# A change to a kernel

A Trainium2 kernel in Tile. Each change is traced through the code before it is run; then its result is given, and at the end why.

## The inputs

From the reference program:

~~~python
D_MODEL = 1024
BATCH = 1
SEQ = 1024
DEPTH = 2
DEC_BATCH = 1
DEC_SEQ = 32
PAST_LEN = 256
CHUNK = 64
Q_BLOCK = 128
PLE_DIM = 256
D_FF = 4 * D_MODEL
MLA_HEADS = 8
MLA_NOPE = 64
MLA_ROPE = 32
MLA_V = 64
MLA_Q_LORA = 384
MLA_KV_LORA = 256
MLA_SCALE = (MLA_NOPE + MLA_ROPE) ** -0.5
RET_HEADS = 8
RET_DK = 32
RET_DV = 64
D_MIX = MLA_HEADS * MLA_V + RET_HEADS * RET_DV
ROPE_THETA = 10000.0
EPS = 1e-6
NEG = -1e30
IN_SPLITS = (MLA_Q_LORA, MLA_KV_LORA, MLA_ROPE, RET_HEADS * RET_DK, RET_HEADS * RET_DK,
             RET_HEADS * RET_DV, RET_HEADS * RET_DV)
D_IN = sum(IN_SPLITS)
kernel_name = "hybrid_mla_retention_streaming_step"
_drawn_inputs = setup_inputs
def setup_inputs(seed: int = 0) -> dict:
    key = jax.random.key(seed)
    ks = jax.random.split(key, 24)
    f32 = jnp.float32
    def nrm(k, shape, scale=1.0):
        return jax.random.normal(k, shape, f32) * scale
    def gain(k, shape):
        return 1.0 + 0.05 * jax.random.normal(k, shape, f32)
    return {
        'x_prompt': nrm(ks[0], (BATCH, SEQ, D_MODEL)),
        'x_sample': nrm(ks[1], (DEC_BATCH, DEC_SEQ, D_MODEL)),
        'cache_ckv': nrm(ks[2], (DEPTH, DEC_BATCH, PAST_LEN, MLA_KV_LORA)),
        'cache_krope': nrm(ks[3], (DEPTH, DEC_BATCH, PAST_LEN, MLA_ROPE)),
        'state_ret': nrm(ks[4], (DEPTH, DEC_BATCH, RET_HEADS, RET_DK, RET_DV)),
        'p_prompt': nrm(ks[5], (DEPTH, BATCH, SEQ, PLE_DIM)),
        'p_sample': nrm(ks[6], (DEPTH, DEC_BATCH, DEC_SEQ, PLE_DIM)),
        'norm_mix_w': gain(ks[7], (DEPTH, D_MODEL)),
        'w_in': nrm(ks[8], (DEPTH, D_MODEL, D_IN), D_MODEL ** -0.5),
        'q_norm_w': gain(ks[9], (DEPTH, MLA_Q_LORA)),
        'w_uq': nrm(ks[10], (DEPTH, MLA_Q_LORA, MLA_HEADS * (MLA_NOPE + MLA_ROPE)), MLA_Q_LORA ** -0.5),
        'kv_norm_w': gain(ks[11], (DEPTH, MLA_KV_LORA)),
        'w_ukv': nrm(ks[12], (DEPTH, MLA_KV_LORA, MLA_HEADS * (MLA_NOPE + MLA_V)), MLA_KV_LORA ** -0.5),
        'ret_gn_w': gain(ks[13], (DEPTH, RET_HEADS * RET_DV)),
        'w_out': nrm(ks[14], (DEPTH, D_MIX, D_MODEL), D_MIX ** -0.5),
        'norm_ffn_w': gain(ks[15], (DEPTH, D_MODEL)),
        'w_ff1': nrm(ks[16], (DEPTH, D_MODEL, D_FF), D_MODEL ** -0.5),
        'w_ff2': nrm(ks[17], (DEPTH, D_FF, D_MODEL), D_FF ** -0.5),
        'norm_ple_w': gain(ks[18], (DEPTH, D_MODEL)),
        'w_ple_gate': nrm(ks[19], (DEPTH, D_MODEL, D_MODEL), D_MODEL ** -0.5),
        'w_ple_proj': nrm(ks[20], (DEPTH, PLE_DIM, D_MODEL), PLE_DIM ** -0.5),
        'final_norm_w': gain(ks[21], (D_MODEL,)),
    }
def setup_inputs(seed=0):
    import zlib
    import numpy as np
    out = dict(_drawn_inputs(seed))
    spreads = {}
    factors = {'q_norm_w': 8.0, 'norm_ple_w': 7.07}
    for name, (base, spread) in spreads.items():
        noise = np.random.default_rng([zlib.crc32(name.encode()), seed]).standard_normal(out[name].shape)
        drawn = base * np.exp(spread * noise) if base else spread * noise
        out[name] = __import__('jax').numpy.asarray(drawn.astype(out[name].dtype))
    for name, factor in factors.items():
        out[name] = (out[name] * factor).astype(out[name].dtype)
    return out
~~~

## The kernel

This version passes the check below. Parts that the changes do not touch are left out, as marked.

~~~python
from contextlib import ExitStack
import numpy as np
import concourse.bass as bass
from concourse import mybir
from concourse._compat import with_exitstack
F32 = mybir.dt.float32
F32R = mybir.dt.float32r
I32 = mybir.dt.int32
AF = mybir.ActivationFunctionType
ALU = mybir.AluOpType
AX = mybir.AxisListType
PSUM = bass.MemoryType.PSUM
DRAM = bass.MemoryType.DRAM
DM, SEQ, DEC, PAST, DEPTH = 1024, 1024, 32, 256, 2
T = SEQ + DEC
# ... lines 16 to 22 stand in the diff
GR = [(0, 384), (384, 384), (768, 288)]
TOK = [0, 128, 256, 384, 512, 640, 768, 896, 928]
SHUF = list(range(16, 32)) + list(range(16))
ROWS = 46
C_ID, C_ONE, C_BM, C_HM, C_KRC, C_KRS, C_KD, C_GL, C_QD, C_NV = (
# ... lines 28 to 30 left out
def stream_plan():
    plan = [("rq", m, 1024) for m in range(2)] + [("rk", m, 1024) for m in range(2)]
    for pc in range(4):
# ... lines 34 to 47 stand in the diff
        plan.append(("pg", m, 1024))
    return plan
class Core:
    def __init__(self, ctx, tc, wflat):
        self.tc, self.nc, self.wflat = tc, tc.nc, wflat
        self.sb = ctx.enter_context(tc.tile_pool(name="sb", bufs=1))
        self.psp = ctx.enter_context(tc.tile_pool(name="psp", bufs=1, space=PSUM))
        self.dram = ctx.enter_context(tc.tile_pool(name="dram", bufs=1, space=DRAM))
        self.blocks, off = [], 0
        for _ in range(DEPTH):
            for kind, _, n in stream_plan():
                self.blocks.append((kind, n, off))
                off += 128 * n
        self.n_dma = self.n_split = self.n_taken = self.n_done = 0
# ... lines 62 to 67 stand in the diff
    def row(self, n, dt=F32, w=T):
        return self.sb.tile([128, w], dt, name=self.name(n), tag="row", bufs=ROWS)
    def rrow(self, n, w=T):
        return self.row(n, F32R, w)
    def pair(self, n):
        return self.rrow(n + "h"), self.rrow(n + "l")
# ... lines 74 to 80 stand in the diff
        return self.psp.tile([128, 2, 512], F32, name=self.name(n), tag="ps2", bufs=2)
    def load(self):
        if self.n_dma == len(self.blocks):
            return
        _, n, off = self.blocks[self.n_dma]
# ... lines 86 to 90 left out
    def cut(self):
# ... lines 92 to 94 left out
        hi, lo = self.rrow("wh", n), self.rrow("wl", n)
# ... lines 96 to 103 left out
    def take(self, kind):
        assert self.blocks[self.n_taken][0] == kind
        if self.n_split == self.n_taken:
            self.cut()
        self.n_taken += 1
        return self.hl.pop(self.n_taken - 1)
    def unit(self, ns):
        self.t += ns
        self.pump()
        while True:
            ready = [d for d in self.due if d[0] <= self.t]
            if not ready:
                return
            self.due = [d for d in self.due if d[0] > self.t]
            for d in ready:
                d[1]()
    def later(self, ns, fn):
        self.due.append((self.t + ns, fn))
    def flush(self):
        while self.due:
# ... lines 124 to 126 left out
        self.due.remove(d)
        d[1]()
# ... lines 129 to 137 stand in the diff
                i += 1
    def mul(self, out, a, b):
# ... lines 140 to 148 stand in the diff
            out=lo, in0=src, scalar=w, in1=hi.bitcast(F32), op0=ALU.mult, op1=ALU.subtract)
    def ssq(self, accs, g, src, first):
        gn = GR[g][1]
        if first:
            accs[g] = self.tmp("acc")
            self.nc.scalar.activation(out=accs[g][:, :gn], in_=src, func=AF.Square)
        else:
            q = self.tmp("sq")
            self.nc.scalar.activation(out=q[:, :gn], in_=src, func=AF.Square)
# ... lines 158 to 164 stand in the diff
                        op0=ALU.mult, op1=ALU.add)
        for _ in range(3):
# ... lines 167 to 173 stand in the diff
        def compact():
            ps = self.bank("cp")
            for j, t in enumerate(TOK[3 * g : 3 * g + 3]):
                nc.tensor.matmul(ps[:, j : j + 1], lhsT=acc[:, t - g0 : t - g0 + 128],
                                 rhs=self.ones[:, 0:1], start=True, stop=True)
            x = self.small("x")[:, :3]
            y = self.small("y")[:, :3] if r9 is None else r9[:, 3 * g : 3 * g + 3]
            nc.vector.tensor_scalar(out=x, in0=ps[:, :3], scalar1=1.0 / nfeat, scalar2=EPS,
                                    op0=ALU.mult, op1=ALU.add)
            self.rsqrt(y, x)
            d = self.tmp("dg")
            for j in range(3):
                nc.vector.tensor_scalar(out=d[:, 128 * j : 128 * j + 128], in0=self.ident,
                                        scalar1=y[:, j : j + 1], scalar2=None, op0=ALU.mult)
            self.later(d2, lambda: spread(d))
        def spread(d):
            ps = self.bank("bc")
            for o, i, n in [(0, 0, 128), (128, 128, 128), (256, 256, 128) if g < 2 else (256, 352, 32)]:
                nc.tensor.matmul(ps[:, o : o + n], lhsT=self.ones, rhs=d[:, i : i + n],
                                 start=True, stop=True)
            sink(g, ps[:, : GR[g][1]])
# ... lines 195 to 204 stand in the diff
class Encoder:
    def __init__(self, c, cs, io):
# ... lines 207 to 209 left out
        self.qd = [[c.dram.tile([128, T], F32, name=f"qd{h}_{s}") for s in range(2)] for h in range(HEADS)]
        self.md = [c.dram.tile([4, 128, T], F32, name=f"md{s}") for s in range(2)]
# ... lines 212 to 218 left out
        for g0, gn in GR:
            for k in range(8):
                nc.sync.dma_start(out=self.H[k][:, g0 : g0 + gn], in_=self.x[k][:, g0 : g0 + gn])
        self.A = [c.pair("a") for _ in range(8)]
# ... lines 223 to 225 left out
        for g, (g0, gn) in enumerate(GR):
# ... lines 227 to 242 left out
    def new_norm(self):
        self.bc = self.c.row("bc")
        self.nst = {}
        self.r9 = self.c.sb.tile([128, 9], F32, name=self.c.name("r9"), tag="r9", bufs=2)
    def keep_norm(self, g, ps):
        g0, gn = GR[g]
# ... lines 249 to 254 left out
    def split_next(self, k, g, gain):
        g0, gn = GR[g]
        hi, lo = self.A[k]
        self.c.wsplit(hi[:, g0 : g0 + gn], lo[:, g0 : g0 + gn], self.H[k][:, g0 : g0 + gn], gain)
    def ends(self, g, accs, gains, sink=None):
# ... lines 260 to 263 left out
    def project(self):
        c, nc, cs = self.c, self.nc, self.cs
        v, sc = nc.vector, nc.scalar
        A = self.A
# ... lines 268 to 271 left out
        for kind in ("rq", "rk"):
            rot[kind] = [c.row(kind) for _ in range(2)]
# ... lines 274 to 280 stand in the diff
                    a, b = c.tmp("ra")[:, :gn], c.tmp("rb")[:, :gn]
                    self.scaled(a, ps, g)
                    v.stream_shuffle(out=b, in_=a, mask=SHUF)
                    c.mul(b, b, rope_s[:, g0 : g0 + gn])
                    c.mul(a, a, rope_c[:, g0 : g0 + gn])
                    c.add(rot[kind][m][:, g0 : g0 + gn], a, b)
# ... lines 287 to 292 left out
        krt = c.sb.tile([128, 9, ROPE], F32, name=c.name("krt"), tag="krt", bufs=1)
        self.kry = c.sb.tile([128, 9, ROPE], F32, name=c.name("kry"), tag="kry", bufs=1)
        self.half9 = c.sb.tile([128, 9], F32, name=c.name("half9"), tag="half9", bufs=1)
        v.tensor_scalar(out=self.half9, in0=self.r9, scalar1=0.5, scalar2=None, op0=ALU.mult)
# ... lines 297 to 303 stand in the diff
                for ev in events.pop(u, []):
                    ev()
                u += 1
        assert not events
        self.A = None
        self.queries()
    def token_major(self, pc, rv, gs, gnw, krt=None):
        c, sc, v = self.c, self.nc.scalar, self.nc.vector
# ... lines 312 to 315 left out
        for t, tok in enumerate(TOK):
# ... lines 317 to 322 left out
            half = slice(512 * (t % 2) + 256 * (pc % 2), 512 * (t % 2) + 256 * (pc % 2) + 256)
# ... lines 324 to 336 left out
    def rope_key(self, krt):
        c, v, cs = self.c, self.nc.vector, self.cs
        cos = cs[:, C_KRC : C_KRC + 144].rearrange("p (t j) -> p t j", j=16)
        sin = cs[:, C_KRS : C_KRS + 144].rearrange("p (t j) -> p t j", j=16)
        x1, x2 = krt[:, :, 0:16], krt[:, :, 16:32]
        y = self.kry
        a, b = (c.tmp("k")[:, :144].rearrange("p (t j) -> p t j", j=16) for _ in range(2))
        c.mul(a, x1, cos)
        c.mul(b, x2, sin)
        v.tensor_tensor(out=y[:, :, 0:16], in0=a, in1=b, op=ALU.subtract)
        a, b = (c.tmp("k")[:, :144].rearrange("p (t j) -> p t j", j=16) for _ in range(2))
        c.mul(a, x1, sin)
        c.mul(b, x2, cos)
        c.add(y[:, :, 16:32], a, b)
        self.nc.sync.dma_start(out=self.kr_o[self.layer], in_=y)
        return
        yield
    def retention(self, rq, rk, rv, gs):
        c, nc, cs = self.c, self.nc, self.cs
        v, sc, te = nc.vector, nc.scalar, nc.tensor
        hm = cs[:, C_HM : C_HM + 4]
        bm = cs[:, C_BM : C_BM + 512]
        live = {}
        o = {}
        def state(smp):
            s = c.sb.tile([128, 2, 256], F32, name=c.name("st"), tag="st", bufs=2)
            if smp:
                raw = c.tmp("st0")[:, :128].rearrange("p (b e) -> p b e", b=2)
                nc.sync.dma_start(out=raw, in_=self.st0[self.layer])
                for hf in range(2):
                    c.mul(s[:, hf].rearrange("p (h e) -> p h e", e=64),
                          raw[:, hf].unsqueeze(1).to_broadcast([128, 4, 64]),
# ... lines 369 to 379 stand in the diff
                state(smp)
# ... lines 381 to 395 stand in the diff
            bd = live.pop("bd")
            ps = c.bank2()
# ... lines 398 to 403 stand in the diff
            dec = cs[:, C_KD + 8 * smp : C_KD + 8 * smp + 8]
# ... lines 405 to 427 stand in the diff
            for hf in range(2):
                gl = C_GL + 2 * smp + hf
                v.scalar_tensor_tensor(out=s[:, hf], in0=s[:, hf], scalar=cs[:, gl : gl + 1],
                                       in1=u[:, 256 * hf : 256 * hf + 256], op0=ALU.mult, op1=ALU.add)
            if t >= 7:
                nc.sync.dma_start(out=self.st_o[self.layer, smp], in_=s)
            if t % 2 == 0:
# ... lines 435 to 452 stand in the diff
            ps = c.bank()
            for k in range(4):
                te.transpose(ps[:, 128 * k : 128 * k + 128], oc[:, 128 * k : 128 * k + 128], c.ident)
            c.t += 440
            n, lo = (128, 0) if t < 8 else (32, 96)
            hl = c.rrow("rm", w=8 * n)
            three = [hl[:, 4 * n * s : 4 * n * s + 4 * n].rearrange("p (k n) -> p k n", n=n) for s in range(2)]
# ... lines 460 to 476 stand in the diff
        raw = [c.row("ckv") for _ in range(2)]
        self.CK = [c.pair("ck") for _ in range(2)]
        accs = {}
        def sink(g, ps):
            g0, gn = GR[g]
            for m in range(2):
                r = raw[m][:, g0 : g0 + gn]
                nc.vector.scalar_tensor_tensor(out=r, in0=r, scalar=self.nv(27 + m), in1=ps,
                                               op0=ALU.mult, op1=ALU.mult)
                c.split(self.CK[m][0][:, g0 : g0 + gn], self.CK[m][1][:, g0 : g0 + gn], r)
                if g == 2:
                    nc.sync.dma_start(out=self.ckv_o[self.layer, m], in_=raw[m])
# ... lines 489 to 495 stand in the diff
                r = raw[m][:, g0 : g0 + gn]
                self.scaled(r, ps, g)
                c.ssq(accs, g, r, m == 0)
                if m == 1:
                    c.norm(accs[g], g, KVL, sink)
                yield
    def latent_q(self):
        c, nc = self.c, self.nc
        self.Q = [c.pair("q") for _ in range(3)]
# ... lines 505 to 509 left out
        def sink(g, ps):
            g0, gn = GR[g]
            for e in range(2):
                c.mul(self.rot[e][:, g0 : g0 + gn], self.rot[e][:, g0 : g0 + gn], ps)
# ... lines 514 to 520 stand in the diff
                q = c.tmp("ql")[:, :gn]
                self.scaled(q, ps, g)
                c.ssq(accs, g, q, m == 0)
                c.wsplit(self.Q[m][0][:, g0 : g0 + gn], self.Q[m][1][:, g0 : g0 + gn], q, self.nv(24 + m))
                if m == 2:
                    self.qst[g] = c.norm(accs[g], g, QL, sink)
# ... lines 527 to 549 stand in the diff
        v, te = nc.vector, nc.tensor
        self.K = [c.pair("k") for _ in range(2)]
        ks = [c.rrow("ks", w=576) for _ in range(2)]
        self.KS = [(r[:, :288], r[:, 288:]) for r in ks]
        self.shared = [slice(64, 128), slice(0, 64)]
        self.own = [slice(0, 64), slice(64, 128)]
# ... lines 556 to 566 left out
        for b in range(3):
            ps = c.bank()
            for t in range(4 if b < 2 else 1):
                src = dup[:, 512 * b + 128 * t : 512 * b + 128 * t + 128] if b < 2 else dup8
# ... lines 571 to 580 left out
        c.split(cp[:, :512], cp[:, 512:], raw)
        self.CP = [(cp[:, 256 * k : 256 * k + 256], cp[:, 512 + 256 * k : 768 + 256 * k]) for k in range(2)]
    def keys(self, p):
        c = self.c
        w = self.ukv
        base = 512 + 256 * (p % 2)
# ... lines 587 to 606 stand in the diff
        w = self.ukv
        self.V = [c.pair("v") for _ in range(2)]
        self.VS = (c.rrow("vsh", w=768), c.rrow("vsl", w=768))
        def tile(ps, key):
            c.mm3(ps, [(*key(k), w[0][:, 256 * k : 256 * k + 256], w[1][:, 256 * k : 256 * k + 256])
                       for k in range(2)])
        for b in range(4):
            ps = c.bank()
            for i in range(2):
# ... lines 616 to 632 stand in the diff
        c.ahead = 2
        self.M = []
        items = []
        for h in range(HEADS):
            order = [0, 3, "s", 1, 2] if h < 7 else [0, 2, "s", 1, 3]
            items += [(h, j) for j in order]
        P, PT = {}, {}
        q = {}
        def load_q(h):
            if h < HEADS:
                q[h] = c.pair("qa")
                for s in range(2):
                    nc.gpsimd.dma_start(out=q[h][s], in_=self.qd[h][s])
        load_q(0)
# ... lines 647 to 653 stand in the diff
                    load_q(h + 1)
                    if h % 2 == 0:
                        if h:
                            if h == 4:
                                vw = self.ukv
                                self.ukv = c.take("ukv")
                            self.keys(h // 2)
                            if h == 4:
                                c.n_done += 1
                        if h == 6:
                            self.load_ret()
                self.K_cur = self.K[h % 2]
                if j == "s":
# ... lines 667 to 680 stand in the diff
        self.CK = self.CP = self.K = self.KS = self.V = self.VS = self.ukv = self.M = self.MR = self.PTS = None
        self.K_cur = None
    def load_ret(self):
        c, nc = self.c, self.nc
        self.MR = [c.pair("mr") for _ in range(4)]
# ... lines 686 to 688 left out
    def softmax(self, ps, rows, shape, n, masked):
# ... lines 690 to 693 left out
        nm, s, r = c.small("nm")[rows, 0:1], c.small("s")[rows, 0:1], c.small("r")[rows, 0:1]
        v.tensor_reduce(out=nm, in_=ps, axis=shape, op=ALU.max, negate=True)
        P = c.row("P", w=n) if n > 384 else c.tmp("P", n)
        o = P[rows, :n]
# ... lines 698 to 705 stand in the diff
        k = self.K[h % 2]
        n = 128 * (i + 1)
        nb = 1 if n <= 512 else 2
        w = n // nb
        ps = c.bank2("S")
        qs = [x[:, 128 * i : 128 * i + 128] for x in q]
# ... lines 712 to 716 left out
    def score_sample(self, h, q):
        c = self.c
        ps = c.bank2("S")
        c.mm3(ps[:, 0, :288], [(q[0][:, 928:1056], q[1][:, 928:1056], *self.KS[h % 2])])
        c.unit(370)
        return self.softmax(ps[96:128, 0, :288], slice(96, 128), AX.X, 288, None)
    def turn_weights(self, item, P):
# ... lines 724 to 729 stand in the diff
            ps = c.bank()
# ... lines 731 to 737 stand in the diff
        for b in range(j + 1):
            last = b == j
            ps = c.bank()
            o = 0
            for kb in (2 * b, 2 * b + 1):
                for qt in range(2):
                    if kb <= 2 * j + qt:
# ... lines 745 to 751 stand in the diff
    def weigh(self, item, PT):
        c = self.c
        h, j = item
        p, e = h // 2, h % 2
        s = self.own[e]
        vc = slice(128 * (p % 2), 128 * (p % 2) + 128)
        if len(self.M) == p:
            self.M.append(c.pair("m"))
        M = self.M[p]
        if j == "s":
            if h % 4 != 3:
                return
            pts = self.PTS.rearrange("p (s b n) -> p s b n", s=2, b=3)
            for p in (h // 2 - 1, h // 2):
                ps = c.bank()[:, :64]
                n = slice(64 * (p % 2), 64 * (p % 2) + 64)
                for b in range(3):
                    r = slice(0, 128) if b < 2 else slice(96, 128)
                    v = [x[r, 256 * b + 128 * (p % 2) : 256 * b + 128 * (p % 2) + 128] for x in self.VS]
# ... lines 771 to 777 stand in the diff
        for kb in range(2 * j + 2):
            v = [x[:, 256 * (kb % 4) : 256 * (kb % 4) + 256][:, vc] for x in self.V[kb // 4]]
            pt = PT[kb // 2]
            n = 256 if kb <= 2 * j else 128
# ... lines 782 to 788 stand in the diff
        self.H = [c.row("h") for _ in range(8)]
        for k in range(8):
            nc.sync.dma_start(out=self.H[k], in_=self.hd[k] if self.layer else self.x[k])
        self.new_norm()
# ... lines 793 to 799 stand in the diff
            h = self.H[m][:, g0 : g0 + gn]
            c.add(h, h, ps)
# ... lines 802 to 805 left out
    def eight(self, kind, one):
# ... lines 807 to 810 left out
        ws = [self.c.take(kind) for _ in range(2)]
        for g in range(3):
            for m in (6, 7):
                one(m, g, ws[m - 6])
    def ffn(self):
# ... lines 816 to 826 stand in the diff
                    r = c.tmp("r")[:, :gn]
                    s = c.tmp("s")[:, :gn]
# ... lines 829 to 866 stand in the diff
        for k in range(2):
            raw = c.row("praw")
            nc.sync.dma_start(out=raw, in_=self.p[self.layer, k])
            self.PP.append(c.pair("p"))
            c.wsplit(*self.PP[k], raw, 0.5)
    def ple(self):
        c, nc = self.c, self.nc
        bc, nst = self.bc, self.nst
        last = self.layer == DEPTH - 1
        accs, wp = {}, {}
# ... lines 877 to 883 stand in the diff
            z, u = c.tmp("z")[:, :gn], c.tmp("u")[:, :gn]
# ... lines 885 to 891 stand in the diff
            nc.vector.scalar_tensor_tensor(out=u, in0=z, scalar=1.0, in1=pj, op0=ALU.add, op1=ALU.mult)
            h = self.H[m][:, g0 : g0 + gn]
            c.add(h, h, u)
# ... lines 895 to 908 left out
        ws = [get(6), get(7)]
# ... lines 910 to 912 left out
        self.PP = None
    def finish(self, g, ps):
        c, nc = self.c, self.nc
        g0, gn = GR[g]
# ... lines 917 to 923 left out
def drive(gen):
    for _ in gen:
# ... lines 926 to 928 left out
def tile_encoder(ctx: ExitStack, tc, *aps):
    nc = tc.nc
# ... lines 931 to 937 stand in the diff
def blk(w):
    return w.reshape(-1, 128, w.shape[1]).transpose(1, 0, 2).reshape(128, -1)
def tables():
    f = np.float32
    pos = np.concatenate([np.arange(SEQ), PAST + np.arange(DEC)]).astype(f)
    half = ROPE // 2
# ... lines 944 to 963 left out
    own = (i[:, None] // 32 == np.arange(4)[None, :]).astype(float)
    cst[:, C_BM : C_BM + 512] = np.tile(np.repeat(own, 64, 1), (1, 2))
    cst[:, C_HM : C_HM + 4] = own
    tok = np.array(TOK)[:, None] + i[None, :]
# ... lines 968 to 971 left out
    for hf in range(2):
# ... lines 973 to 978 left out
def stream(i):
    out = []
    swap = np.r_[16:32, 0:16]
    for l in range(DEPTH):
# ... lines 983 to 985 left out
        for kind, x, n in stream_plan():
# ... lines 987 to 989 left out
            elif kind == "tm":
                pc, k0, nk, w = x
                b = blk(tm[128 * k0 : 128 * (k0 + nk), 256 * pc : 256 * pc + w])
            elif kind == "uq":
# ... lines 994 to 999 left out
                b = np.concatenate(b, 1)
            elif kind == "ukv":
                kv = w_ukv.reshape(KVL, HEADS, 128)
                vv = kv[:, 4 * x : 4 * x + 4, 64:].reshape(KVL, 256)
                kk = [kv[:, 4 * x + 2 * j : 4 * x + 2 * j + 2, :64].reshape(KVL, 128) for j in range(2)]
                b = np.concatenate([blk(vv), blk(kk[0]), blk(kk[1])], 1)
# ... lines 1006 to 1016 stand in the diff
def layout(i):
    both = lambda a, b: np.concatenate([a, b], -2)
# ... lines 1019 to 1035 left out
def unlay(r):
    y = r["y"].reshape(DM, T).T
    ckv = r["ckv_o"].reshape(DEPTH, KVL, T).transpose(0, 2, 1)
# ... lines 1039 to 1046 left out
    return tuple(np.ascontiguousarray(o) for o in out)
def kernel(**inputs):
# ... lines 1049 to 1053 left out
    aps = {k: nc.dram_tensor(k, a.shape, mybir.dt.from_np(a.dtype), kind="ExternalInput").ap()
           for k, a in arrays.items()}
    for k, shape in _OUTS.items():
        aps[k] = nc.dram_tensor(k, shape, F32, kind="ExternalOutput").ap()
# ... lines 1058 to 1061 left out
~~~

## The check

Each version is built for the chip and then run in the instruction-level simulator with its race detector on. The run must end, and the outputs must be finite and agree with the reference within bounds. A version can fail by a data race, a semaphore race, a deadlock, NaN or inf, wrong values, a read of memory that it has not written, or a refusal by the build. The simulator fills memory that was never written with NaN and refuses most reads of bytes that still belong to an earlier tile. Tile gives a tile its slot at its first write; tiles of one tag take their slots in the order in which the code first writes them, while other ready work may be reordered; a deadlock over slots is found when the kernel is built.

## Change 1, to the kernel above

~~~diff
--- before.py
+++ after.py
@@ -16,7 +16,8 @@
 HEADS, NOPE, ROPE, VD, QL, KVL = 8, 64, 32, 64, 384, 256
 RDK, RDV = 32, 64
 DFF, PLE = 4096, 256
-NCH = DFF // 256
+FCH = 512
+NCH, FT = DFF // FCH, FCH // 128
 SCALE = (NOPE + ROPE) ** -0.5
 EPS = 1e-6
 NEG = -1e30
@@ -34,14 +35,12 @@
         w = 256 if pc < 3 else 288
         ks = [4, 4] if pc < 3 else [3, 3, 2]
         plan += [("tm", (pc, sum(ks[:i]), n, w), n * w) for i, n in enumerate(ks)]
-    plan += [("ckv", m, 1024) for m in range(2)] + [("ql", m, 1024) for m in range(3)]
+    plan += [("ql", m, 1024) for m in range(3)] + [("ckv", m, 1024) for m in range(2)]
     plan += [("uq", b, 768) for b in range(4)] + [("ukv", b, 1024) for b in range(2)]
     plan += [("out", m, 1024) for m in range(8)]
-    plan += [("ff1", m, 1024) for m in range(2)]
     for c in range(NCH):
-        if c + 1 < NCH:
-            plan += [("ff1", 2 * c + 2 + m, 1024) for m in range(2)]
-        plan += [("ff2", (c, b), 1024) for b in range(2)]
+        plan += [("ff1", FT * c + m, 1024) for m in range(FT)]
+        plan += [("ff2", (c, b), 1024) for b in range(4)]
     for m in range(8):
         if m % 4 == 0:
             plan.append(("pp", m // 4, 1024))
@@ -62,6 +61,7 @@
         self.raw, self.hl = {}, {}
         self.ahead, self.n_raw = 4, 2
         self.t, self.due, self.uid = 0.0, [], 0
+        self.pend = []
     def name(self, n):
         self.uid += 1
         return f"{n}_{self.uid}"
@@ -74,7 +74,7 @@
     def tmp(self, n, w=384):
         return self.sb.tile([128, w], F32, name=self.name(n), tag="tmp", bufs=8)
     def small(self, n, w=8):
-        return self.sb.tile([128, w], F32, name=self.name(n), tag="small", bufs=32)
+        return self.sb.tile([128, w], F32, name=self.name(n), tag=f"small{w}", bufs=32 if w == 8 else 2)
     def bank(self, n="ps"):
         return self.psp.tile([128, 512], F32, name=self.name(n), tag="ps", bufs=4)
     def bank2(self, n="ps2"):
@@ -129,9 +129,20 @@
     def need(self, state):
         while not state["done"]:
             self.next_due()
+    def hold(self, out, fn):
+        self.pend.append((out.tensor.name, fn))
+    def tick(self, keep=0):
+        while len(self.pend) > keep:
+            self.pend.pop(0)[1]()
+    def settle(self, *aps):
+        names = {a.tensor.name for a in aps}
+        if any(p[0] in names for p in self.pend):
+            self.tick()
     def mm3(self, ps, terms, start=True, stop=True):
         n = 3 * len(terms)
         i = 0
+        if self.pend:
+            self.settle(*(a for term in terms for a in term))
         for lh, ll, rh, rl in terms:
             for a, b in ((lh, rh), (lh, rl), (ll, rh)):
                 self.nc.tensor.matmul(ps, lhsT=a, rhs=b, start=start and i == 0, stop=stop and i == n - 1)
@@ -140,9 +151,15 @@
         self.nc.vector.tensor_tensor(out=out, in0=a, in1=b, op=ALU.mult)
     def add(self, out, a, b):
         self.nc.vector.tensor_tensor(out=out, in0=a, in1=b, op=ALU.add)
-    def split(self, hi, lo, src):
+    def split(self, hi, lo, src, late=False):
         self.nc.scalar.copy(hi, src)
-        self.nc.vector.tensor_tensor(out=lo, in0=src, in1=hi.bitcast(F32), op=ALU.subtract)
+        def low():
+            self.nc.vector.tensor_tensor(out=lo, in0=src, in1=hi.bitcast(F32), op=ALU.subtract)
+        if late:
+            self.tick()
+            self.hold(lo, low)
+        else:
+            low()
     def wsplit(self, hi, lo, src, w):
         self.nc.scalar.activation(out=hi, in_=src, func=AF.Copy, scale=w)
         self.nc.vector.scalar_tensor_tensor(
@@ -158,7 +175,7 @@
             self.add(accs[g][:, :gn], accs[g][:, :gn], q[:, :gn])
     def rsqrt(self, y, x):
         v = self.nc.vector
-        t = self.small("nt")[:, : x.shape[1]]
+        t = self.small("nt", max(8, x.shape[1]))[:, : x.shape[1]]
         v.tensor_scalar(out=t.bitcast(I32), in0=x.bitcast(I32), scalar1=1, scalar2=None,
                         op0=ALU.logical_shift_right)
         v.tensor_scalar(out=y.bitcast(I32), in0=t.bitcast(I32), scalar1=-1, scalar2=0x5F3759DF,
@@ -167,7 +184,7 @@
             self.mul(t, y, y)
             v.scalar_tensor_tensor(out=t, in0=t, scalar=-0.5, in1=x, op0=ALU.mult, op1=ALU.mult)
             v.scalar_tensor_tensor(out=y, in0=t, scalar=1.5, in1=y, op0=ALU.add, op1=ALU.mult)
-    def norm(self, acc, g, nfeat, sink, r9=None, d1=1200, d2=2600):
+    def norm(self, acc, g, nfeat, sink, r9=None, d1=3600, d2=3600):
         nc = self.nc
         g0 = GR[g][0]
         state = {"done": False}
@@ -195,10 +212,10 @@
             state["done"] = True
         self.later(d1, compact)
         return state
-    def product(self, w, nk, a, g, evac, stride=128, off=0):
+    def product(self, w, nk, a, g, off=0):
         g0, gn = GR[g]
         ps = self.bank()[:, :gn]
-        cut = [slice(off + stride * k, off + stride * k + 128) for k in range(nk)]
+        cut = [slice(off + 128 * k, off + 128 * k + 128) for k in range(nk)]
         self.mm3(ps, [(w[0][:, cut[k]], w[1][:, cut[k]], a[k][0][:, g0 : g0 + gn], a[k][1][:, g0 : g0 + gn])
                       for k in range(nk)])
         return ps
@@ -274,7 +291,7 @@
             for m in range(2):
                 w = c.take(kind)
                 for g, (g0, gn) in enumerate(GR):
-                    ps = c.product(w, 8, A, g, None)
+                    ps = c.product(w, 8, A, g)
                     if g == 2:
                         c.n_done += 1
                     c.unit(24 * (gn / 2.4 + 3))
@@ -297,7 +314,7 @@
         events = self.retention(rot["rq"], rot["rk"], rv, gs)
         del rot, rv
         dense = [lambda: self.token_major(2, None, gs, gnw, krt), lambda: self.token_major(3, None, gs, gnw, krt),
-                 lambda: self.rope_key(krt), self.latent_kv, self.latent_q]
+                 lambda: self.rope_key(krt), self.latent_q, self.latent_kv]
         u = 0
         for gen in dense:
             for _ in gen():
@@ -369,11 +386,11 @@
                           hm.unsqueeze(2).to_broadcast([128, 4, 64]))
             else:
                 v.memset(s, 0.0)
-            live["s"] = s
+            live["s", smp] = s
         def table(smp):
             d = c.row("dec", w=1024)
             nc.sync.dma_start(out=d, in_=self.dtab[smp])
-            live["d"] = d
+            live["d", smp] = d
         def prep(t):
             smp = int(t == 8)
             if t in (0, 8):
@@ -381,15 +398,13 @@
                 table(smp)
             tok = TOK[t]
             bd = c.row("bd", w=1024)
-            for hf in range(2):
-                q = rq[hf][:, tok : tok + 128]
-                c.mul(bd[:, 512 * hf : 512 * hf + 512].rearrange("p (h n) -> p h n", n=128),
-                      q.unsqueeze(1).to_broadcast([128, 4, 128]),
-                      hm.unsqueeze(2).to_broadcast([128, 4, 128]))
             qd = c.tmp("qd")
             for hf in range(2):
                 off = C_QD + 256 * smp + 128 * hf
                 c.mul(qd[:, 128 * hf : 128 * hf + 128], rq[hf][:, tok : tok + 128], cs[:, off : off + 128])
+            for h in range(8):
+                sc.activation(out=bd[:, 128 * h : 128 * h + 128], in_=rq[h // 4][:, tok : tok + 128],
+                              func=AF.Copy, scale=hm[:, h % 4 : h % 4 + 1])
             live["bd"], live["qd", t] = bd, qd
         def scores(t):
             tok, smp = TOK[t], int(t == 8)
@@ -398,6 +413,7 @@
             kt = c.bank()
             for hf in range(2):
                 te.transpose(kt[:, 128 * hf : 128 * hf + 128], rk[hf][:, tok : tok + 128], c.ident)
+            for hf in range(2):
                 te.matmul(ps[:, hf], lhsT=rk[hf][:, tok : tok + 128], rhs=bd[:, 512 * hf : 512 * hf + 512],
                           start=True, stop=True)
             kd = c.tmp("kd")[:, :256]
@@ -405,23 +421,24 @@
             c.mul(kd.rearrange("p (h d) -> p h d", d=32), kt[:, :256].rearrange("p (h d) -> p h d", d=32),
                   dec.unsqueeze(2).to_broadcast([128, 8, 32]))
             am = c.row("am", w=1024)
-            c.mul(am.rearrange("p (b n) -> p b n", b=2), ps, live["d"].rearrange("p (b n) -> p b n", b=2))
+            for hf in range(2):
+                c.mul(am[:, 512 * hf : 512 * hf + 512], ps[:, hf], live["d", smp][:, 512 * hf : 512 * hf + 512])
             live["kd", t], live["am", t] = kd, am
             c.t += 2000
         def mix(t):
             smp = int(t == 8)
-            am, kd, qd, s = live.pop(("am", t)), live.pop(("kd", t)), live.pop(("qd", t)), live["s"]
+            am, kd, qd, s = live.pop(("am", t)), live.pop(("kd", t)), live.pop(("qd", t)), live["s", smp]
             vt = rv[t // 2][:, 512 * (t % 2) : 512 * (t % 2) + 512]
             po, ss = c.bank(), c.bank()
+            for hf in range(2):
+                te.matmul(ss[:, 256 * hf : 256 * hf + 256], lhsT=kd[:, 128 * hf : 128 * hf + 128],
+                          rhs=vt[:, 256 * hf : 256 * hf + 256], start=True, stop=True)
             for hf in range(2):
                 te.matmul(po[:, 256 * hf : 256 * hf + 256], lhsT=qd[:, 128 * hf : 128 * hf + 128], rhs=s[:, hf],
                           start=True, stop=False)
                 for h in range(4 * hf, 4 * hf + 4):
                     te.matmul(po[:, 64 * h : 64 * h + 64], lhsT=am[:, 128 * h : 128 * h + 128],
                               rhs=vt[:, 64 * h : 64 * h + 64], start=False, stop=h == 4 * hf + 3)
-            for hf in range(2):
-                te.matmul(ss[:, 256 * hf : 256 * hf + 256], lhsT=kd[:, 128 * hf : 128 * hf + 128],
-                          rhs=vt[:, 256 * hf : 256 * hf + 256], start=True, stop=True)
             c.t += 3600
             u = c.row("su", w=512)
             c.mul(u, ss, bm)
@@ -435,18 +452,23 @@
                 o[t // 2] = c.row("o", w=1024)
             oc = o[t // 2][:, 512 * (t % 2) : 512 * (t % 2) + 512]
             o3, p3 = oc.rearrange("p (h e) -> p h e", e=64), po.rearrange("p (h e) -> p h e", e=64)
-            mu, x, r = c.small("mu"), c.small("x"), c.small("r")
+            mu = c.small("mu")
             v.tensor_reduce(out=mu, in_=p3, axis=AX.X, op=ALU.add)
             v.tensor_scalar(out=mu, in0=mu, scalar1=-1.0 / 64, scalar2=None, op0=ALU.mult)
             c.add(o3, p3, mu.unsqueeze(2).to_broadcast([128, 8, 64]))
+        def spread(t):
+            oc = o[t // 2][:, 512 * (t % 2) : 512 * (t % 2) + 512]
             sq = c.row("osq", w=512)
             sc.activation(out=sq, in_=oc, func=AF.Square)
-            v.tensor_reduce(out=x, in_=sq.rearrange("p (h e) -> p h e", e=64), axis=AX.X, op=ALU.add)
+            v.tensor_reduce(out=self.var[:, t], in_=sq.rearrange("p (h e) -> p h e", e=64), axis=AX.X, op=ALU.add)
+        def roots(t0, n):
+            x = self.var[:, t0 : t0 + n].rearrange("p t h -> p (t h)")
             v.tensor_scalar(out=x, in0=x, scalar1=1.0 / 64, scalar2=EPS, op0=ALU.mult, op1=ALU.add)
-            c.rsqrt(r, x)
-            c.mul(o3, o3, r.unsqueeze(2).to_broadcast([128, 8, 64]))
+            c.rsqrt(self.rs[:, t0 : t0 + n].rearrange("p t h -> p (t h)"), x)
         def gate(t):
             half = slice(512 * (t % 2), 512 * (t % 2) + 512)
+            o3 = o[t // 2][:, half].rearrange("p (h e) -> p h e", e=64)
+            c.mul(o3, o3, self.rs[:, t].unsqueeze(2).to_broadcast([128, 8, 64]))
             c.mul(o[t // 2][:, half], o[t // 2][:, half], gs[t // 2][:, half])
         def turn(t):
             oc = o[t // 2][:, 512 * (t % 2) : 512 * (t % 2) + 512]
@@ -460,17 +482,28 @@
             c.split(three[0], three[1], ps.rearrange("p (k n) -> p k n", n=128)[:, :, lo:])
             tok = TOK[t] + lo
             for s in range(2):
-                nc.sync.dma_start(out=self.md[s].rearrange("k p t -> p k t")[:, :, tok : tok + n], in_=three[s].bitcast(F32))
+                nc.sync.dma_start(out=self.md[s].rearrange("k p t -> p k t")[:, :, tok : tok + n],
+                                  in_=three[s].bitcast(F32))
+        self.var = c.sb.tile([128, 9, 8], F32, name=c.name("var"), tag="var", bufs=1)
+        self.rs = c.sb.tile([128, 9, 8], F32, name=c.name("rs"), tag="rs", bufs=1)
         events = {}
+        def at(u, fn, *args):
+            events.setdefault(u, []).append(lambda: fn(*args))
         prep(0)
         for t in range(9):
-            at = [(2 * t, scores), (2 * t + 1, mix)]
+            at(2 * t, scores, t)
+            if t:
+                at(2 * t, spread, t - 1)
             if t < 8:
-                at.append((2 * t + 1, lambda i: prep(i + 1)))
-            g = max(10 + t, 2 * t + 2)
-            at += [(g, gate), (g + 1, turn)]
-            for u, fn in at:
-                events.setdefault(u, []).append(lambda fn=fn, t=t: fn(t))
+                at(2 * t + 1, prep, t + 1)
+            at(2 * t + 1, mix, t)
+        at(10, roots, 0, 4)
+        at(18, spread, 8)
+        at(18, roots, 4, 5)
+        for t in range(9):
+            u = 11 + 2 * t if t < 4 else 14 + t
+            at(u, gate, t)
+            at(u + 1, turn, t)
         return events
     def latent_kv(self):
         c, nc = self.c, self.nc
@@ -489,7 +522,7 @@
         for m in range(2):
             w = c.take("ckv")
             for g, (g0, gn) in enumerate(GR):
-                ps = c.product(w, 8, self.A, g, None)
+                ps = c.product(w, 8, self.A, g)
                 if g == 2:
                     c.n_done += 1
                 c.unit(24 * (gn / 2.4 + 3))
@@ -514,7 +547,7 @@
         for m in range(3):
             w = c.take("ql")
             for g, (g0, gn) in enumerate(GR):
-                ps = c.product(w, 8, self.A, g, None)
+                ps = c.product(w, 8, self.A, g)
                 if g == 2:
                     c.n_done += 1
                 c.unit(24 * (gn / 2.4 + 3))
@@ -527,23 +560,31 @@
                 yield
     def queries(self):
         c, nc = self.c, self.nc
+        qs = {}
+        def store(h):
+            for s, q in enumerate(qs.pop(h)):
+                nc.sync.dma_start(out=self.qd[h][s], in_=q.bitcast(F32))
         for h in range(HEADS):
             if h % 2 == 0:
                 w = c.take("uq")
             q = c.pair("qh")
             for g, (g0, gn) in enumerate(GR):
-                ps = c.product(w, 3, self.Q, g, None, off=384 * (h % 2))
+                ps = c.product(w, 3, self.Q, g, off=384 * (h % 2))
                 if h % 2 == 1 and g == 2:
                     c.n_done += 1
                 c.unit(9 * (gn / 2.4 + 3))
                 z = c.tmp("qz")[:, :gn]
                 c.need(self.qst[g])
                 c.mul(z, ps, self.rot[h % 2][:, g0 : g0 + gn])
-                c.split(q[0][:, g0 : g0 + gn], q[1][:, g0 : g0 + gn], z)
-            for s in range(2):
-                nc.sync.dma_start(out=self.qd[h][s], in_=q[s].bitcast(F32))
+                c.tick()
+                if g == 0 and h:
+                    store(h - 1)
+                c.split(q[0][:, g0 : g0 + gn], q[1][:, g0 : g0 + gn], z, late=True)
+            qs[h] = q
             if h == 1:
                 self.keys_begin()
+        c.tick()
+        store(HEADS - 1)
         self.Q = self.rot = None
     def keys_begin(self):
         c, nc = self.c, self.nc
@@ -587,20 +628,21 @@
         for g in range(4):
             gn = GR[g][1] if g < 3 else PAST
             if g < 3:
-                ps = c.product(w, 2, self.CK, g, None, off=base)
+                ps = c.product(w, 2, self.CK, g, off=base)
             else:
                 ps = c.bank()[:, :PAST]
                 c.mm3(ps, [(w[0][:, base + 128 * k : base + 128 * k + 128],
                             w[1][:, base + 128 * k : base + 128 * k + 128], *self.CP[k]) for k in range(2)])
+            c.tick()
             for e in range(2):
                 s = self.own[e]
                 if g < 2:
-                    c.split(*(k[s, GR[g][0] : GR[g][0] + gn] for k in self.K[e]), ps[s])
+                    c.split(*(k[s, GR[g][0] : GR[g][0] + gn] for k in self.K[e]), ps[s], late=True)
                 elif g == 2:
-                    c.split(*(k[s, 768:1024] for k in self.K[e]), ps[s, 0:256])
-                    c.split(*(k[s, 256:288] for k in self.KS[e]), ps[s, 256:288])
+                    c.split(*(k[s, 768:1024] for k in self.K[e]), ps[s, 0:256], late=True)
+                    c.split(*(k[s, 256:288] for k in self.KS[e]), ps[s, 256:288], late=True)
                 else:
-                    c.split(*(k[s, 0:256] for k in self.KS[e]), ps[s])
+                    c.split(*(k[s, 0:256] for k in self.KS[e]), ps[s], late=True)
             c.unit(6 * (gn / 2.4 + 3))
     def values(self):
         c = self.c
@@ -616,17 +658,18 @@
                 t = 256 * b + 128 * i
                 tile(ps[:, 256 * i : 256 * i + 256],
                      lambda k: (self.CK[k][0][:, t : t + 128], self.CK[k][1][:, t : t + 128]))
+            c.tick()
             o = 512 * (b % 2)
-            c.split(*(x[:, o : o + 512] for x in self.V[b // 2]), ps)
+            c.split(*(x[:, o : o + 512] for x in self.V[b // 2]), ps, late=True)
             c.unit(1300)
         ps = c.bank()
         for i in range(2):
             tile(ps[:, 256 * i : 256 * i + 256],
                  lambda k: tuple(x[:, 128 * i : 128 * i + 128] for x in self.CP[k]))
-        c.split(*(x[:, 0:512] for x in self.VS), ps)
+        c.split(*(x[:, 0:512] for x in self.VS), ps, late=True)
         ps = c.bank()
         tile(ps[:, :256], lambda k: tuple(x[:, 928:1056] for x in self.CK[k]))
-        c.split(*(x[:, 512:768] for x in self.VS), ps[:, :256])
+        c.split(*(x[:, 512:768] for x in self.VS), ps[:, :256], late=True)
         c.unit(2000)
     def attend(self):
         c, nc = self.c, self.nc
@@ -647,7 +690,7 @@
         self.ukv = c.take("ukv")
         self.keys(0)
         self.values()
-        for m, (h, j) in enumerate(items + [(None, None)] * 2):
+        for m, (h, j) in enumerate(items + [(None, None)] * 3):
             if h is not None:
                 if m % 5 == 0:
                     q.pop(h - 1, None)
@@ -667,14 +710,15 @@
                     P[m] = [self.score_sample(h, q[h])]
                 else:
                     P[m] = [self.score(h, 2 * j, q[h])]
-            if m >= 2:
-                self.weigh(items[m - 2], PT.pop(m - 2))
-                if m == 21:
+            if m >= 3:
+                self.weigh(items[m - 3], PT.pop(m - 3))
+                if m == 22:
                     self.values()
             if h is not None and j != "s":
                 P[m].append(self.score(h, 2 * j + 1, q[h]))
-            if 1 <= m <= len(items):
-                PT[m - 1] = self.turn_weights(items[m - 1], P.pop(m - 1))
+            if 2 <= m < len(items) + 2:
+                PT[m - 2] = self.turn_weights(items[m - 2], P.pop(m - 2))
+        c.tick()
         c.n_done += 1
         c.ahead = 4
         self.A = self.M + self.MR
@@ -698,8 +742,11 @@
         if len(ps.shape) == 3:
             o = o.rearrange("p (b n) -> p b n", b=ps.shape[1])
         nc.scalar.activation(out=o, in_=ps, func=AF.Exp, bias=nm, accum_out=s)
-        v.reciprocal(out=r, in_=s)
-        v.tensor_scalar(out=P[rows, :n], in0=P[rows, :n], scalar1=r, scalar2=None, op0=ALU.mult)
+        c.tick()
+        def normal():
+            v.reciprocal(out=r, in_=s)
+            v.tensor_scalar(out=P[rows, :n], in0=P[rows, :n], scalar1=r, scalar2=None, op0=ALU.mult)
+        c.hold(P, normal)
         return P
     def score(self, h, i, q):
         c = self.c
@@ -724,6 +771,7 @@
         c, nc = self.c, self.nc
         te = nc.tensor
         h, j = item
+        c.settle(*P)
         if j == "s":
             if h % 4 == 0:
                 self.PTS = c.rrow("pts", w=768)
@@ -731,7 +779,7 @@
             for b, o in enumerate((0, 128, 160)):
                 te.transpose(ps[:, 32 * b : 32 * b + 32], P[0][96:128, o : o + 128], c.ident[96:128, 96:128])
             to = self.PTS.rearrange("p (s b h n) -> p s b h n", s=2, b=3, h=4)
-            c.split(to[:, 0, :, h % 4], to[:, 1, :, h % 4], ps[:, :96].rearrange("p (b n) -> p b n", b=3))
+            c.split(to[:, 0, :, h % 4], to[:, 1, :, h % 4], ps[:, :96].rearrange("p (b n) -> p b n", b=3), late=True)
             c.unit(330)
             return None
         out = []
@@ -745,7 +793,7 @@
                         te.transpose(ps[:, o : o + 128], P[qt][:, 128 * kb : 128 * kb + 128], c.ident)
                         o += 128
             pt = c.rrow("pt", w=1024)
-            c.split(pt[:, :o], pt[:, 512 : 512 + o], ps[:, :o])
+            c.split(pt[:, :o], pt[:, 512 : 512 + o], ps[:, :o], late=True)
             out.append(pt)
             c.unit(o * 0.85)
         return out
@@ -771,7 +819,7 @@
                     c.mm3(ps, [(*v, pts[r, 0, b, n], pts[r, 1, b, n])], b == 0, b == 2)
                 for e in range(2):
                     c.split(*(x[self.own[e], 1024:1056] for x in self.M[p]),
-                            ps[self.own[e], 32 * e : 32 * e + 32])
+                            ps[self.own[e], 32 * e : 32 * e + 32], late=True)
                 c.unit(960)
             return
         ps = c.bank()[:, :256]
@@ -782,7 +830,7 @@
             o = 256 * (kb % 2)
             c.mm3(ps[:, 256 - n :], [(*v, pt[:, o : o + n], pt[:, 512 + o : 512 + o + n])],
                   kb == 0, kb == 2 * j + 1)
-        c.split(*(x[s, 256 * j : 256 * j + 256] for x in M), ps[s])
+        c.split(*(x[s, 256 * j : 256 * j + 256] for x in M), ps[s], late=True)
         c.unit((2 * j + 2) * 327)
     def out_proj(self):
         c, nc = self.c, self.nc
@@ -793,7 +841,7 @@
         accs = {}
         def one(m, g, w):
             g0, gn = GR[g]
-            ps = c.product(w, 8, self.A, g, None)
+            ps = c.product(w, 8, self.A, g)
             if g == 2:
                 c.n_done += 1
             c.unit(24 * (gn / 2.4 + 3))
@@ -816,11 +864,11 @@
         c, nc = self.c, self.nc
         accs, hid = {}, {}
         def first(i):
-            hid[i] = [c.pair("f") for _ in range(2)]
-            for m in range(2):
+            hid[0] = [c.pair("f") for _ in range(FT)]
+            for m in range(FT):
                 w = c.take("ff1")
                 for g, (g0, gn) in enumerate(GR):
-                    ps = c.product(w, 8, self.A, g, None)
+                    ps = c.product(w, 8, self.A, g)
                     if g == 2:
                         c.n_done += 1
                     c.unit(24 * (gn / 2.4 + 3))
@@ -829,38 +877,35 @@
                     nc.vector.scalar_tensor_tensor(out=r, in0=ps, scalar=0.0, in1=self.rms(g),
                                                    op0=ALU.max, op1=ALU.mult)
                     nc.scalar.activation(out=s, in_=r, func=AF.Square)
-                    c.split(hid[i][m][0][:, g0 : g0 + gn], hid[i][m][1][:, g0 : g0 + gn], s)
+                    c.split(hid[0][m][0][:, g0 : g0 + gn], hid[0][m][1][:, g0 : g0 + gn], s)
         def second(i, m, g, w):
             g0, gn = GR[g]
-            ps = c.product(w, 2, hid[i], g, None, off=256 * (m % 4))
-            c.unit(6 * (gn / 2.4 + 3))
+            ps = c.product(w, FT, hid[0], g, off=512 * (m % 2))
+            c.unit(3 * FT * (gn / 2.4 + 3))
             h = self.H[m][:, g0 : g0 + gn]
             c.add(h, h, ps)
             if i == NCH - 1:
                 self.split_next(m, g, self.nv(16 + m))
                 c.ssq(accs, g, h, m == 0)
-        first(0)
         for i in range(NCH):
-            if i + 1 < NCH:
-                first(i + 1)
-            if i == NCH - 1:
-                self.load_ple()
-            if i < NCH - 1:
-                for b in range(2):
-                    w = c.take("ff2")
-                    for m in range(4 * b, 4 * b + 4):
-                        for g in range(3):
-                            second(i, m, g, w)
-                    c.n_done += 1
-            else:
+            first(i)
+            last = i == NCH - 1
+            for b in range(2 if last else 4):
+                w = c.take("ff2")
+                for m in (2 * b, 2 * b + 1):
+                    for g in range(3):
+                        second(i, m, g, w)
+                c.n_done += 1
+            if last:
                 ws = [c.take("ff2") for _ in range(2)]
                 self.new_norm()
                 for g in range(3):
-                    for m in range(8):
-                        second(i, m, g, ws[m // 4])
+                    for m in range(4, 8):
+                        second(i, m, g, ws[m // 2 - 2])
                     self.nst[g] = c.norm(accs[g], g, DM, self.keep_norm, self.r9)
                 c.n_done += 2
-            hid.pop(i)
+        hid.pop(0)
+        self.load_ple()
     def load_ple(self):
         c, nc = self.c, self.nc
         self.PP = []
@@ -877,7 +922,7 @@
         nrm = {}
         def one(m, g, w):
             g0, gn = GR[g]
-            ps = c.product(w, 8, self.A, g, None)
+            ps = c.product(w, 8, self.A, g)
             if g == 2:
                 c.n_done += 1
             c.unit(24 * (gn / 2.4 + 3))
@@ -885,7 +930,7 @@
             c.need(nst[g])
             c.mul(z, ps, bc[:, g0 : g0 + gn])
             nc.scalar.activation(out=z, in_=z, func=AF.Tanh, scale=0.5)
-            pj = c.product(wp[m // 4], 2, self.PP, g, None, off=256 * (m % 4))
+            pj = c.product(wp[m // 4], 2, self.PP, g, off=256 * (m % 4))
             if g == 2 and m % 4 == 3:
                 c.n_done += 1
             c.unit(6 * (gn / 2.4 + 3))
@@ -931,7 +976,7 @@
     io = dict(zip(_IO, aps))
     c = Core(ctx, tc, io.pop("w"))
     cs = c.sb.tile([128, NC], F32, name="cs")
-    with tc.manual_schedule():
+    with tc.manual_schedule(engines={mybir.EngineType.SP, mybir.EngineType.Pool}):
         nc.sync.dma_start(out=cs, in_=io.pop("cst"))
         c.ident, c.ones = cs[:, C_ID : C_ID + 128], cs[:, C_ONE : C_ONE + 128]
         Encoder(c, cs, io).run()
@@ -1006,11 +1051,12 @@
             elif kind in ("out", "ff1", "pg"):
                 src = {"out": "w_out", "ff1": "w_ff1", "pg": "w_ple_gate"}[kind]
                 b = blk(i[src][l][:, 128 * x : 128 * x + 128])
+            elif kind == "ff2":
+                src = i["w_ff2"][l][FCH * x[0] : FCH * x[0] + FCH]
+                b = np.concatenate([blk(src[:, 128 * m : 128 * m + 128]) for m in (2 * x[1], 2 * x[1] + 1)], 1)
             else:
-                rows, first = ((slice(256 * x[0], 256 * x[0] + 256), 4 * x[1]) if kind == "ff2"
-                               else (slice(0, 256), 4 * x))
-                src = i["w_ff2" if kind == "ff2" else "w_ple_proj"][l][rows]
-                b = np.concatenate([blk(src[:, 128 * m : 128 * m + 128]) for m in range(first, first + 4)], 1)
+                src = i["w_ple_proj"][l]
+                b = np.concatenate([blk(src[:, 128 * m : 128 * m + 128]) for m in range(4 * x, 4 * x + 4)], 1)
             assert b.shape == (128, n), (kind, x, b.shape, n)
             out.append(b.ravel())
     return np.concatenate(out)
~~~

### Trace

1. Hunks in order.
- Constants and plan: `FCH = 512`, so `NCH, FT` = 8, 4; `ql` before `ckv`; four `ff1` then four `ff2` per chunk.
- `Core`: `pend`, `hold`/`tick`/`settle`, `split(late=True)`; `small` tags keyed by width; norm delays 3600/3600; `product` loses two arguments.
- `project`: `latent_q` before `latent_kv`.
- Retention: `live` keyed by `smp`, `bd` made on ScalarE, `ss` before `po`, new `spread`/`roots`, tiles `var`, `rs`, new event times.
- `queries`: delayed stores. `keys`, `values`, `weigh`, `turn_weights`: late splits. `attend`: lag 3 instead of 2. `softmax`: normalisation held.
- `ffn`: one `hid` of four pairs, `load_ple` last. `manual_schedule` names SP and Pool only. `stream` repacks `ff2`.

2. Stream against plan. An `ff2` block takes 512 rows; `blk` of 128 columns is 512 wide, two columns blocks give 1024, matching n. The reader uses `off=512 * (m % 2)`, four k-steps of 128: m=5 reads 512..1023. For b=0, m is 0,1; b=3, m is 6,7. In the last chunk `ws[m // 2 - 2]` gives index 0 for 4,5 and 1 for 6,7. `pp` keeps 256 columns per m. Indices agree.

3. Can a held low half be read before it is emitted? `split` copies hi, ticks the old entry, then holds; `softmax` also ticks before holding, so at most one is pending. The matmul readers of K, KS, V, VS, pt, PTS pass through `mm3`, which settles by tensor name; names carry a uid. `turn_weights` transposes P without `mm3`, but begins with `c.settle(*P)`. M leaves by `c.tick()` at the end of `attend`. In `queries`, `c.tick()` precedes `store(h - 1)`, and the last store follows another tick. Every path is covered.

4. PSUM tiles read by a held subtraction: in `turn_weights`, b=1 is transposed into a second bank before its split ticks b=0, so two of four `ps` slots are held. In `keys`, g=2 makes two splits per e from one bank; the next group ticks. No slot in program order waits on a later instruction.

5. Lag 3 in `attend`. There are 40 items, m reaches 42. `turn_weights` runs for m=2..41 on item m-2; `weigh` for m=3..42 on m-3. PT is made one trip before its pop. V must change after item 19 is weighed (m=22) and before item 20 (m=23); `if m == 22: self.values()` comes after the weigh. Sample item 17 is weighed at m=20, before VS changes and before the new PTS at m=24.

6. Does lag 3 exhaust 46 `row` slots? Row-sized P counts for j=0,3,s,1,2 are 0,2,0,1,2; PT counts 1,4,0,2,3. At the turn of (3,s,1): 2+0+1+4 = 7; of (2,0,3): 2+0+2+3 = 7. At m=33: K 4, V 4, VS 2, KS 2, q 4, M 8, MR 8, PTS 1 = 33. With 7 that is 40, leaving six. CK, CP and `ukv` had their last read in `keys(3)` at m=30. With `ahead = 2`, two pairs and two raw rows would reach exactly 46. The bodies of `load` and `cut` are left out, so whether the raw tiles use this tag is not shown; even the heavier reading fits.

7. Retention events. Dense units: nine per `token_major`, nine of `ql`, six of `ckv`, if the unseen loop yields per token. `spread(3)` is at u=8 before `roots(0,4)` at 10. At 18 the list order is `spread(8)`, `roots(4,5)`, `turn(3)`, `gate(4)`. `gate(3)` is at 17, its turn at 18; the last turn is 23, below 33. Gate t needs `gs` from unit 9+t; 11+2t and 14+t are later. `prep(8)` at u=15 now precedes `mix(7)`, but the state key `("s", 0)` keeps the old state, and tag `st` has two slots.

8. `bd` values: column block h takes `rq[h // 4]` scaled by `hm[:, h % 4]`, the same product as before. An ACTIVATE accepts a [128,1] scale. `var` and `rs` views of 32 and 40 columns are contiguous; `rsqrt` takes `small32` and `small40`, two slots each. The growth, about 1.2 KiB per partition, cannot be totalled since NC is left out.

9. Rows in retention: A 16, rq/rk 4, rv plus o at most 6, gs 5, gnw 1, dec 1, bd 1, bc 1 give 35 when o is allocated at u=9; ahead 4 plus two raw rows give 45. At u=13 the count repeats, since rv has shrunk. It fits.

10. Reordered norms. Does `keys` read CK before the kv sink writes it? kv group 2 is normed at the last unit; compact and spread need about 8 µs of unit time, and one head of queries advances 4.0 µs. CK is used by `keys(0)` after eight heads. `tmp`: at the ql/kv boundary two or three acc/dg tiles meet one new acc and two scratch tiles, under eight.

11. FFN. Rows: H 8, A 16, hid 8, bc up to 2, weights 8, raw 2 = 44. `first(i)` rewrites `hid[0]` after every `second(i - 1)`. `split_next` writes A in the last chunk only, after the last `first`. PP rows come after hid is finished.

12. Scheduling of PE, ACT and DVE is no longer by hand. Could slots deadlock? First writes per tag keep code order, and program order needs no more slots than exist, so the earliest unissued instruction always gets its slot. Could `po`'s second `start=True` overtake the first half's adds in that bank? The Trainium skill says `first_mm` clears the bits of the whole bank × quadrants, so this would replace partial sums. The groups share one tile, and Tile tracks dependencies by bank, with queue order for two TensorE instructions; the printed lines show no escape from that order, although the rule for disjoint columns is the least certain point.

13. Forecast: no certain fault was met. The riskiest new access is the late low half and held P, closed by `self.settle(...)` in `mm3` and `c.settle(*P)`. Remaining doubt lies in row slots at m=33 and in accumulation groups sharing a bank under the freer scheduling. A pass is expected.

Verdict before the run: it passes the check (chance of passing: 75 in 100).

### Result

The version passed the check.

## Why change 1 passed

A near version deadlocked:

~~~text
DeadlockException: Deadlock detected!
Tile ps_632_3866 (needed by I-3867, InstMatmult from kernel.py::792) is waiting for a slot of tag 'ps' of pool 'psp' (bufs=4); all of that tag's slots are held by ps_625_3837, ps_626_3845, ps_628_3852, ps_630_3859.
If the tiles on a line above must be live at the same time, raise bufs= for their tag or give some of them another tag.
  line 1103, in kernel: with _tile.TileContext(nc) as tc:
~~~

From that version to this one:

~~~diff
--- before.py
+++ after.py
@@ -157,4 +157,5 @@
             self.nc.vector.tensor_tensor(out=lo, in0=src, in1=hi.bitcast(F32), op=ALU.subtract)
         if late:
+            self.tick()
             self.hold(lo, low)
         else:
@@ -690,5 +691,5 @@
         self.keys(0)
         self.values()
-        for m, (h, j) in enumerate(items + [(None, None)] * 2):
+        for m, (h, j) in enumerate(items + [(None, None)] * 3):
             if h is not None:
                 if m % 5 == 0:
@@ -710,12 +711,12 @@
                 else:
                     P[m] = [self.score(h, 2 * j, q[h])]
-            if m >= 2:
-                self.weigh(items[m - 2], PT.pop(m - 2))
-                if m == 21:
+            if m >= 3:
+                self.weigh(items[m - 3], PT.pop(m - 3))
+                if m == 22:
                     self.values()
             if h is not None and j != "s":
                 P[m].append(self.score(h, 2 * j + 1, q[h]))
-            if 1 <= m <= len(items):
-                PT[m - 1] = self.turn_weights(items[m - 1], P.pop(m - 1))
+            if 2 <= m < len(items) + 2:
+                PT[m - 2] = self.turn_weights(items[m - 2], P.pop(m - 2))
         c.tick()
         c.n_done += 1
@@ -976,5 +977,5 @@
     c = Core(ctx, tc, io.pop("w"))
     cs = c.sb.tile([128, NC], F32, name="cs")
-    with tc.manual_schedule():
+    with tc.manual_schedule(engines={mybir.EngineType.SP, mybir.EngineType.Pool}):
         nc.sync.dma_start(out=cs, in_=io.pop("cst"))
         c.ident, c.ones = cs[:, C_ID : C_ID + 128], cs[:, C_ONE : C_ONE + 128]
~~~

The change could most easily have broken at the four PSUM slots of tag `ps`. A late split out of PSUM postpones the subtraction that is a bank's last reader, so every such pending entry can keep a bank. In `split`, the `self.tick()` before `self.hold(lo, low)` emits the older subtraction first. `softmax` ticks too, so at most one entry is ever pending. One held bank plus the one being filled makes two of `bufs=4`.

The near version lacked that tick. In its trip with j = "s", `weigh` of j=0 held one bank. No second score followed whose `softmax` would tick, and `c.settle(*P)` did not fire, since P of j=3 had already been normalised. `turn_weights` of j=3 then took four more. The ids fit: ps_625 from `weigh`, then ps_626, ps_628 and ps_630 with a `pt` name between each, and ps_632 as the fifth. The message's line 792 is the `te.transpose` there, one line above its place after the tick was added.

The subtractions that would free the slots come later in the code, and the near version's `manual_schedule()` keeps every engine in the written order, hence the cycle. This rule comes from the code and the message. With lag 3, that turn falls in the j=1 trip, where the second score's `softmax` ticks after `weigh`. By code order only the four turn banks then remain held. The tail would still need five: at m=41 `weigh` of (7, 1) holds one bank, no score follows, and `turn_weights` of (7, 3) takes four. The pair also changes `manual_schedule`; neither the lag nor the scheduling change is run without the tick, so the pair does not show what either would do alone.

The trace in hindsight. The forecast was right. Steps 3 and 4 decided it: one pending entry at most, two of four `ps` slots held. Two counts are off. Step 8's growth is 256 + 320 + 288 + 288 = 1,152 bytes, nearer 1.1 than 1.2 KiB. Step 9 leaves out the rows `am`, `su`, `osq` and `rm`: at u=10, with `bd` spent, `am` and `osq` make 36 rows, or 46 with its ten weight rows, which still fits 46. Steps 6, 7 and 9 rest partly on left-out lines (`load`, `cut`, the `token_major` loop), and step 12 on a reading of what `manual_schedule(engines=...)` leaves free. The build settles the doubt about row slots at m=33, since a deadlock over slots is found there. The simulator's run settles the accumulation groups sharing `po` for the checker, not for the chip.

To carry over. When a change postpones the last read of a PSUM tile, count the banks that the pending reads keep through the longest run of allocations without a flush, including one left over from the preceding function.
